# A change to a kernel

A Trainium2 kernel in Tile. Each change is traced through the code before it is run; then its result is given, and at the end why.

## The inputs

From the reference program:

~~~python
D_MODEL = 1024
BATCH = 1
SEQ = 1024
DEPTH = 4
DEC_BATCH = 8
DEC_SEQ = 4
PAST_LEN = 4096
PAGE_SIZE = 128
N_MIXERS = 3
N_LAYERS_A = (DEPTH + 2) // 3
N_LAYERS_B = (DEPTH + 1) // 3
N_LAYERS_C = DEPTH // 3
D_CONV = D_MODEL
CONV_A_WIDTH = 3
N_HEADS = 16
HEAD_DIM = D_MODEL // N_HEADS
N_KV = 2
HPG = N_HEADS // N_KV
D_ATT = N_HEADS * HEAD_DIM
CMP_BLOCK = 32
SLC_BLOCK = 64
CMP_PER_SLC = SLC_BLOCK // CMP_BLOCK
TOP_N = 16
N_LOCAL = 2
WINDOW = 512
Q_BLOCK = 32
NEG_INF = -1e30
FORCE = 1e9
D_RNN = D_MODEL
N_RG_BLOCKS = 4
RG_BLOCK = D_RNN // N_RG_BLOCKS
CONV_C_WIDTH = 4
RG_C = 8.0
ALPHA = (2 * DEPTH) ** 0.25
BETA = (8 * DEPTH) ** -0.25
LN_EPS = 1e-5
kernel_name = 'hybrid_conv_nsa_rglru_deepnorm_step'
~~~

The reference program's inputs, by name, type and shape:

~~~text
x_prompt: float32 [1, 1024, 1024]
x_sample: float32 [8, 4, 1024]
cache_nsa_kv: float32 [1, 320, 128, 4, 2, 64]
cache_nsa_win: float32 [1, 8, 512, 2, 2, 64]
state_conv_a: float32 [2, 8, 2, 1024]
state_lru_h: float32 [1, 8, 1024]
state_lru_conv: float32 [1, 8, 3, 1024]
page_table: int32 [8, 32]
ln_g: float32 [4, 1024]
ln_b: float32 [4, 1024]
a_w_in: float32 [2, 1024, 4096]
a_conv_w: float32 [2, 3, 1024]
a_w_out: float32 [2, 1024, 1024]
b_w_in: float32 [1, 1024, 2864]
b_w_cmp: float32 [1, 2, 32, 2, 64]
b_w_out: float32 [1, 1024, 1024]
c_w_in: float32 [1, 1024, 2048]
c_conv_w: float32 [1, 4, 1024]
c_conv_b: float32 [1, 1024]
c_w_a: float32 [1, 4, 256, 256]
c_b_a: float32 [1, 1024]
c_w_x: float32 [1, 4, 256, 256]
c_b_x: float32 [1, 1024]
c_lam: float32 [1, 1024]
c_w_out: float32 [1, 1024, 1024]
~~~

## The kernel

This version passes the check below. Parts that the changes do not touch are left out, as marked.

~~~python
from contextlib import ExitStack
import numpy as np
import concourse.bass as bass
import concourse.tile as tile
from concourse import mybir
F32 = mybir.dt.float32
F32R = mybir.dt.float32r
I32 = mybir.dt.int32
AF = mybir.ActivationFunctionType
ALU = mybir.AluOpType
AX = mybir.AxisListType
PSUM = bass.MemoryType.PSUM
DRAM = bass.MemoryType.DRAM
P = 128
D = 1024
NCH = 8
TP = 1024
TS = 32
T = TP + TS
TC = 352
NB, NT = 8, 4
PAST = 4096
ALPHA = 8 ** 0.25
EPS = 1e-5
BIG = 1e33
LNW = 2112
def shape_constants():
    f = np.float32
    p = np.arange(P)[:, None]
    out = {}
    a = np.arange(1024)[None] - 896
    posm = np.where(a <= p, a - p, -BIG).astype(f)
    w = np.arange(640)[None] - 512
    posw = np.where((w <= p) & (p - w < 512), w - p, -BIG).astype(f)
    c = 32 * (np.arange(60)[None] - 28) + 31
    posc = np.where(c <= p, c - p, -BIG).astype(f)
    out["posm"] = -np.concatenate([posc, posm, posw], 1)
    out["eb"] = (np.arange(60)[None] == 28 + p // 32).astype(f)
    out["m31"] = (p >= 31).astype(f)
    out["idxb"] = ((p % 4) * 8 + np.arange(8)[None]).astype(f)
    r = np.arange(P)
    s, g, t, h = r // 64, r // 32 % 2, r // 8 % 4, r % 8
    slope = (f(2.0) ** (f(-8.0) * (np.arange(1, 17).astype(f)) / f(16))).astype(f)
    srow = slope[g * 8 + h][:, None]
    n = np.arange(128)[None]
    tt = t[:, None]
    out["srow"] = srow
    out["cb"] = (srow * (PAST + tt - (32 * n + 31)).astype(f)).astype(f)
    out["di"] = (PAST + tt - 32 * n).astype(f)
    key = r[:, None] // 8 == r[None] // 8
    out["gs"] = key.astype(f)
    out["fold"] = (r[:, None] % 64 == np.arange(64)[None]).astype(f)
    ntm = np.zeros((P, 4, TS), f)
    for pr in range(4):
        kb, kt = np.arange(TS) // 4, np.arange(TS) % 4
        ok = (kb[None] == 2 * pr + s[:, None]) & (kt[None] <= tt)
        ntm[:, pr] = np.where(ok, srow * (tt - kt[None]), BIG)
    out["ntm"] = ntm.reshape(P, -1)
    u = 4 * np.arange(128)[None, None] + np.arange(4)[None, :, None]
    dist = 512 + tt[:, :, None] - u
    wb = np.where(dist < 512, srow[:, :, None] * dist, BIG).astype(f)
    out["wb"] = wb.reshape(P, 512)
    sel = np.zeros((P, 4, P), f)
    for pr in range(4):
        for row in range(P):
# ... lines 66 to 73 left out
CST, COLS = shape_constants()
SLOPES = (np.float32(2.0) ** (np.float32(-8.0) * (np.arange(1, 17).astype(np.float32)) / np.float32(16))).astype(np.float32)
R_G, R_B, R_CA, R_CC, R_CB, R_BA, R_BX, R_LAM, R_SA, R_SC, R_H = 0, 4, 8, 14, 18, 19, 20, 21, 22, 54, 78
NROWS = 86
class Trunk:
    def __init__(self, ctx, tc, io):
        self.ctx, self.tc, self.nc, self.io = ctx, tc, tc.nc, io
    def pool(self, name, bufs, stack=None, **kw):
        return (stack or self.ctx).enter_context(self.tc.tile_pool(name=name, bufs=bufs, **kw))
    def setup(self):
        nc = self.nc
        self.cp = self.pool("const", 1)
        self.wp = self.pool("w", 3)
        self.bp = self.pool("big", 17)
        self.dp = self.pool("scratch", 1, space=DRAM)
        self.pre = {}
        self.idf = self.cp.tile([P, P], F32, name="idf")
        from concourse.masks import make_identity
        make_identity(nc, self.idf)
        self.ones_m = self.cp.tile([P, P], F32, name="ones_m")
        nc.vector.memset(self.ones_m, 1.0 / D)
    def work(self, stack, nws, ncc):
        self.nwork = getattr(self, "nwork", 0) + 1
        self.ws = self.pool(f"ws{self.nwork}", nws, stack) if nws else None
        self.cc = self.pool(f"c{self.nwork}", ncc, stack)
    def small(self, stack):
        self.nsmall = getattr(self, "nsmall", 0) + 1
        return self.pool(f"l{self.nsmall}", 1, stack)
    def xt(self, dt=F32R, w=LNW):
        return self.bp.tile([P, w], dt, name="x", tag="big")
    def big(self, dt=F32, w=LNW):
        return self.bp.tile([P, w], dt, name="big", tag="big")
    def wsl(self, w=1088, dt=F32):
        return self.ws.tile([P, w], dt, name="ws", tag="ws")
    def ct(self, w=512, dt=F32):
        return self.cc.tile([P, w], dt, name="c", tag="c")
    def cst(self, name, dst):
        a, b = COLS[name]
        self.nc.sync.dma_start(dst, self.io["cst"][:, a:b])
    def params(self, pm):
        nc, io = self.nc, self.io
        self.PT = self.cp.tile([P, NCH, NROWS], F32, name="PT")
        st = self.wsl()
        for r, n, name in ((R_G, 4, "ln_g"), (R_B, 4, "ln_b"), (R_CA, 6, "a_conv_w"), (R_CC, 4, "c_conv_w"), (R_CB, 1, "c_conv_b"),
# ... lines 118 to 120 left out
            if len(a.shape) == 3:
                a = a.rearrange("a b c -> (a b) c")
            if len(a.shape) == 4:
                a = a.rearrange("a b d c -> (a b d) c")
            nc.sync.dma_start(st[r:r + n, 0:D], a)
        for h in range(2):
            ps = pm.tile([P, 4, P], F32, name="aux", tag="aux")
            for k in range(4):
                c = 4 * h + k
                nc.tensor.transpose(ps[:, k, 0:NROWS], st[0:NROWS, c * P:(c + 1) * P], self.idf[0:NROWS, 0:NROWS])
            nc.vector.tensor_copy(self.PT[:, 4 * h:4 * h + 4, :], ps[:, :, 0:NROWS])
    def par(self, c, r):
        return self.PT[:, c, r:r + 1]
    def split(self, hi, lo, src, eng_hi="act", eng_lo="dve"):
        nc = self.nc
        if eng_hi == "act":
            nc.scalar.copy(hi, src)
        else:
            nc.vector.tensor_copy(hi, src)
        e = nc.vector if eng_lo == "dve" else nc.gpsimd
        e.tensor_sub(lo, src, hi.bitcast(F32))
    def get_w(self, key, fn):
        if key not in self.pre:
            self.pre[key] = fn()
        return self.pre.pop(key)
    def fetch(self, items):
        for key, fn in items:
            self.pre[key] = fn()
    def load_w(self, src, lo="dve", small=False):
        nc = self.nc
        if small:
            w = self.wp.tile([P, LNW], F32R, name="w", tag="w")[:, 0:2048].rearrange("p (a k f) -> p a k f", a=2, k=8)
            for i in range(2):
                st = self.ct(512).rearrange("p (k f) -> p k f", k=4)
                nc.sync.dma_start(st, src[512 * i:512 * i + 512].rearrange("(k p) f -> p k f", p=P))
                self.split(w[:, 0, 4 * i:4 * i + 4], w[:, 1, 4 * i:4 * i + 4], st, "act", lo)
            return w
        st = self.wsl(1024).rearrange("p (k f) -> p k f", k=8)
        nc.sync.dma_start(st, src.rearrange("(k p) f -> p k f", p=P))
        w = self.wp.tile([P, LNW], F32R, name="w", tag="w")[:, 0:2048].rearrange("p (a k f) -> p a k f", a=2, k=8)
        self.split(w[:, 0], w[:, 1], st, "act", lo)
        return w
    def dense(self, ps, w, X, j):
        for _ in self.dense_steps(ps, w, X, slice(j * TC, (j + 1) * TC)):
            pass
    def dense_steps(self, ps, w, X, sl):
        n = 0
        for k in range(NCH):
            xh, xl = X[k][:, 0, sl], X[k][:, 1, sl]
            for a, b in ((w[:, 0, k], xh), (w[:, 0, k], xl), (w[:, 1, k], xh)):
                self.nc.tensor.matmul(ps, a, b, start=n == 0, stop=n == 23)
                n += 1
            if k % 2:
                yield
    def view2(self, t):
        return t[:, 0:2 * T].rearrange("p (a n) -> p a n", a=2)
    def mm(self, pm):
        return pm.tile([P, 512], F32, name="mm", tag="mm")
    def aux(self, pm, dt=F32):
        return pm.tile([P, 512], dt, name="aux", tag="aux")
    def load_x(self, pm):
        nc, io = self.nc, self.io
        X = [self.view2(self.xt()) for _ in range(NCH)]
        toks = [(i * P, P) for i in range(8)] + [(TP, TS)]
        tiles = []
        for i, (t0, n) in enumerate(toks):
# ... lines 187 to 193 left out
        for grp in (toks[0:3], toks[3:6], toks[6:9]):
# ... lines 195 to 201 left out
    def out_phase(self, pm, wsrc, U, X, ln, lp, res=None, spill=None, final=None, nxt=()):
# ... lines 203 to 207 left out
        stat = lp.tile([P, 3, 24], F32, name="stat")
        W = {}
        order = [(c, j) for c in range(5) for j in range(3)] + [(c, j) for j in range(3) for c in (5, 6, 7)]
        PIECES = ((0, 0), (P, 0), (224, 32))
        def norm(j):
# ... lines 213 to 229 left out
            RB = []
# ... lines 231 to 288 left out
    def put_rows(self, pm, SC, n, dests):
        nc = self.nc
        rows = self.wsl(D)
        for h in range(2):
            ps = self.aux(pm)
            for k in range(4):
                nc.tensor.transpose(ps[0:n, k * P:(k + 1) * P], SC[:, 4 * h + k, 0:n], self.idf)
            nc.vector.tensor_copy(rows[0:n, h * 512:(h + 1) * 512], ps[0:n, :])
        for a, b, dst in dests:
            nc.sync.dma_start(dst, rows[a:b, 0:D])
    def layer_a(self, pm, a, X, lp, side=None):
        nc, io = self.nc, self.io
        stt = nc.vector.scalar_tensor_tensor
        win = io["a_w_in"][a]
        U = [None] * NCH
        SC = lp.tile([P, NCH, 36], F32, name="SC")
# ... lines 305 to 356 left out
    def first_a(self, a):
        win = self.io["a_w_in"][a]
        return [(("a", a, w, 0), lambda w=w: self.load_w(win[:, w * D:w * D + P])) for w in (0, 2, 3)]
    def softplus(self, lp):
        nc = self.nc
        t = lp.tile([P, 12, NCH], F32, name="sp")
        lam = self.PT[:, :, R_LAM]
        x, n, r, e, f, c, m, acc = (t[:, i] for i in range(8))
# ... lines 365 to 400 left out
    def layer_c(self, pm, X, lp):
        nc, io = self.nc, self.io
        stt = nc.vector.scalar_tensor_tensor
        win = io["c_w_in"][0]
        SC = lp.tile([P, NCH, 36], F32, name="SC")
        sp, hb = self.softplus(lp)
        U = [None] * NCH
        def conv_in(n):
            ucs = []
            for c in (2 * n, 2 * n + 1):
                W = self.get_w(("c", c), lambda: self.load_w(win[:, c * P:(c + 1) * P]))
# ... lines 412 to 441 left out
        def gates(n, ucs):
# ... lines 443 to 445 left out
            wax = self.wp.tile([P, LNW], F32R, name="w", tag="w")[:, 0:2048].rearrange("p (a w k f) -> p a w k f", a=2, w=2, k=2)
# ... lines 447 to 491 left out
        def gate_out(n, h2):
            for i in range(2):
                c = 2 * n + i
                W = self.load_w(win[:, D + c * P:D + (c + 1) * P])
# ... lines 496 to 506 left out
        prev = None
# ... lines 508 to 517 left out
    def first_c(self):
        win = self.io["c_w_in"][0]
        return [(("c", c), lambda c=c: self.load_w(win[:, c * P:(c + 1) * P])) for c in (0, 1)]
# ... lines 521 to 524 left out
        state = {}
# ... lines 526 to 544 left out
    def cache_setup(self):
        nc, io = self.nc, self.io
        self.raw = self.dp.tile([NB, P, 32, 256], F32, name="raw")
        self.kcd = self.dp.tile([P, NB, 256], F32, name="kcd")
        pt = self.cp.tile([P, NB], I32, name="pt")
        src = io["page_table"].rearrange("b p -> p b")
        for q in range(4):
            nc.sync.dma_start(pt[q::4, :], src)
        ptf, ix = self.cp.tile([P, NB], F32, name="ptf"), self.cp.tile([P, NB], F32, name="ix")
        nc.vector.tensor_copy(ptf, pt)
        self.cst("idxb", ix)
        idf, idx = self.cp.tile([P, NB, 8], F32, name="idf8"), self.cp.tile([P, NB, 8], I32, name="idx8")
# ... lines 557 to 562 left out
    def compress_part(self, b0):
        nc, io = self.nc, self.io
        acc = self.wsl(1024).rearrange("p (b f) -> p b f", b=4)
        for jg in range(8):
# ... lines 567 to 570 left out
            for b in range(b0, b0 + 4):
                G = self.big()[:, 0:2048]
# ... lines 573 to 587 left out
    def kv_weights(self, half, k2):
        nc = self.nc
        c0, nw = D + 384 * half, 384 + 48 * half
        pool, tag = (self.wp, "w") if k2 < 3 else (self.bp, "big")
        w = pool.tile([P, LNW], F32R, name=tag, tag=tag)[:, 0:4 * nw].rearrange("p (a k f) -> p a k f", a=2, k=2)
        st = self.wsl(2 * nw).rearrange("p (k f) -> p k f", k=2)
        nc.sync.dma_start(st, self.io["b_w_in"][0][k2 * 256:(k2 + 1) * 256, c0:c0 + nw].rearrange("(k p) f -> p k f", p=P))
        self.split(w[:, 0], w[:, 1], st, "act", "dve")
        return w
    def first_b(self):
        win = self.io["b_w_in"][0]
        return [(("q", c), lambda c=c: self.load_w(win[:, c * P:(c + 1) * P])) for c in range(3)]
    def q_stack(self, q, ps, c, sl, n):
        nc = self.nc
        g = c // 4
        rh, rl = slice(64 * g, 64 * g + 64), slice(64 - 64 * g, 128 - 64 * g)
        for hl in range(2):
            sc = -0.125 / float(SLOPES[2 * c + hl])
            src = ps[64 * hl:64 * hl + 64, 0:n]
            nc.scalar.activation(q[rh, hl, sl], src, AF.Copy, scale=sc)
            nc.vector.scalar_tensor_tensor(out=q[rl, hl, sl], in0=src, scalar=sc, in1=q[rh, hl, sl].bitcast(F32), op0=ALU.mult, op1=ALU.subtract)
    def q_tile(self):
        return self.big(F32R)[:, 0:2048].rearrange("p (a n) -> p a n", a=2)
    def b_queries(self, pm, X, bs):
        nc = self.nc
        win = self.io["b_w_in"][0]
        QS = bs.tile([P, NCH, TS], F32, name="QS")
        q0 = self.q_tile()
        for c in range(NCH):
            W = self.get_w(("q", c), lambda: self.load_w(win[:, c * P:(c + 1) * P]))
# ... lines 618 to 628 left out
    def b_project(self, pm, X, bs, ds, side):
        nc, io = self.nc, self.io
        K = [self.big(F32R).rearrange("p (g n) -> p g n", g=2) for _ in range(2)]
        KL = self.big(F32R).rearrange("p (b n) -> p b n", b=2)
        V = [self.big(F32R)[:, 0:2048].rearrange("p (g t f) -> p g t f", g=2, t=8) for _ in range(2)]
        VC = bs.tile([32, 2, P], F32R, name="VC")
        KN = ds.tile([P, 2, 2, TS], F32R, name="KN")
        VN = ds.tile([32, 2, 2, P], F32R, name="VN")
        G = bs.tile([P, 8, 48], F32, name="G")
        GS = ds.tile([P, 48], F32, name="GSm")
# ... lines 639 to 641 left out
        eb = ds.tile([P, 60], F32, name="eb")
        self.cst("eb", eb)
        m31 = ds.tile([P, 1], F32, name="m31")
# ... lines 645 to 650 left out
        def put_k(br, ps, g0, n):
            off = 32 if br == 0 else 0
            for g in range(2):
                kd = K[br]
                r0, r1 = slice(64 * g, 64 * g + 64), slice(64 - 64 * g, 128 - 64 * g)
                sl = slice(g0, g0 + n)
                nc.scalar.copy(kd[r0, g, sl], ps[r0, 0:n])
                nc.scalar.copy(kd[r1, g, sl], ps[r0, 0:n])
                nc.vector.tensor_sub(KL[r0, br, sl], ps[r0, 0:n], kd[r0, g, sl].bitcast(F32))
        for half in range(2):
# ... lines 661 to 733 left out
    def scores(self, ps, QB, ks, pr, n):
        m = 0
        for s in range(2):
            kh, kl = ks[s]
            for a, k in ((0, kh), (0, kl), (1, kh)):
                self.nc.tensor.matmul(ps[:, 0:n], QB[:, a, 2 * pr + s], k, start=m == 0, stop=m == 5)
                m += 1
    def decode_gates(self, pm, B, bs):
        nc = self.nc
        ghm = bs.tile([P, 16], F32, name="ghm")
# ... lines 744 to 746 left out
        gm = bs.tile([32, 48], F32, name="gm")
        nc.vector.tensor_copy(gm, B["GS"][96:128])
        GR = bs.tile([P, 4, 3], F32, name="GR")
# ... lines 750 to 762 left out
    def decode_prepare(self, pm, QS, bs):
        nc, io = self.nc, self.io
        ts = nc.vector.tensor_scalar
        srow = bs.tile([P, 1], F32, name="srow")
# ... lines 767 to 769 left out
        QB = self.big(F32R)[:, 0:2048].rearrange("p (a b m) -> p a b m", a=2, b=NB)
# ... lines 771 to 786 left out
        PC, DM = pcd[:, 0], pcd[:, 1]
        st = bs.tile([P, 4, 24], F32, name="dst")
# ... lines 789 to 819 left out
    def decode_scores(self, pm, B, bs, pr, out):
        nc, io, Dc = self.nc, self.io, self.Dc
        QB, GR, KN = Dc["QB"], Dc["GR"], B["KN"]
        st = bs.tile([P, 32], F32, name="st", tag="st", bufs=2)
        SN = bs.tile([P, 96], F32, name="SN", tag="SN", bufs=2)
# ... lines 825 to 827 left out
        def keys(srcs):
            k = self.wp.tile([P, LNW], F32R, name="w", tag="w")[:, 0:2048].rearrange("p (s a n) -> p s a n", s=2, a=2)
            for s in range(2):
                tp = self.aux(pm)
                for i in range(4):
                    nc.tensor.transpose(tp[:, i * P:(i + 1) * P], srcs[s][i], self.idf)
                self.split(k[:, s, 0], k[:, s, 1], tp, "act", "dve")
            return [(k[:, s, 0], k[:, s, 1]) for s in range(2)]
        S = [self.xt(F32)[:, 0:2048].rearrange("p (g f) -> p g f", g=4) for _ in range(2)]
# ... lines 837 to 850 left out
        SW = self.ct(512)
# ... lines 852 to 887 left out
        out.update(S=S, SN=SN, SW=SW, wr=wr)
        yield
    def decode_values(self, pm, B, bs, pr, A, OS):
        nc, Dc = self.nc, self.Dc
        VN = B["VN"]
        S, SN, SW, wr = A["S"], A["SN"], A["SW"], A["wr"]
        fold = bs.tile([P, 64], F32, name="fold", tag="fold", bufs=1)
        self.cst("fold", fold)
        O = [pm.tile([P, 512], F32, name="oo", tag="oo")[:, 0:256] for _ in range(2)]
        cnt = [0, 0]
        total = 32 + 1 + 4 + 2
        def pv(ws, vs, n=P):
            k = len(ws)
            tp = self.aux(pm)
            for i, w in enumerate(ws):
                nc.tensor.transpose(tp[0:n, i * P:(i + 1) * P], w, self.idf)
            pt = self.wsl(1024, F32R)[:, 0:k * 256].rearrange("p (i s a r) -> p i s a r", i=k, s=2, a=2)
            src = tp[0:n, 0:k * P].rearrange("p (i s r) -> p i s r", i=k, s=2)
            nc.scalar.copy(pt[0:n, :, :, 0, :], src)
            nc.vector.tensor_sub(pt[0:n, :, :, 1, :], src, pt[0:n, :, :, 0, :].bitcast(F32))
            for i in range(k):
                for s in range(2):
                    nc.tensor.matmul(O[s], pt[0:n, i, s].rearrange("p a r -> p (a r)"), vs[s][i], start=cnt[s] == 0, stop=cnt[s] == total - 1)
                    cnt[s] += 1
        def vsplit(src):
            out = [[], []]
            for s in range(2):
                v = self.wsl(1024, F32R).rearrange("p (j a f) -> p j a f", j=4, a=2)
                self.split(v[:, :, 0], v[:, :, 1], src[:, s], "act" if s else "dve", "pool")
                out[s] = [v[:, i].rearrange("p a f -> p (a f)") for i in range(4)]
            return out
# ... lines 919 to 945 left out
        for g in range(2):
            for par in range(2):
                for s in range(2):
                    b = 2 * pr + s
                    src = ps[64 * g:64 * g + 64, s * 64 + 32 * g:s * 64 + 32 * g + 32].rearrange("p (t h) -> p t h", t=4)[:, :, par::2]
                    dst = OS[64 * par:64 * par + 64, 4 * g:4 * g + 4, 4 * b:4 * b + 4].rearrange("p c t -> p t c")
                    nc.vector.tensor_copy(dst, src)
        yield
    def decode(self, pm, B, bs, OS):
        prev = None
        for pr in range(5):
            A = {}
            sg = self.decode_scores(pm, B, bs, pr, A) if pr < 4 else iter(())
            vg = self.decode_values(pm, B, bs, pr - 1, prev, OS) if prev is not None else iter(())
            while True:
                a, b = next(sg, 0), next(vg, 0)
                if a == 0 and b == 0:
                    break
            prev = A
    def prompt_attention(self, ctx, B, X, q0, OS, ud, bs):
        nc = self.nc
        K, KL, V, VC, G = B["K"], B["KL"], B["V"], B["VC"], B["G"]
        win = self.io["b_w_in"][0]
        psS = self.pool("psS", 2, ctx, space=PSUM)
        psT = self.pool("psT", 2, ctx, space=PSUM)
        psO = self.pool("psO", 1, ctx, space=PSUM)
        psD = self.pool("psD", 1, ctx, space=PSUM)
        zd = self.dp.tile([NCH, P, T], F32, name="zd")
        pp = self.pool("att", 1, ctx)
        posm = self.big()[:, 0:1724]
        self.cst("posm", posm)
        C0, S0, W0 = 0, 60, 60 + 1024
        ring = [self.big(), self.wp.tile([P, LNW], F32, name="w", tag="w")]
        ring += [pp.tile([P, 1696], F32, name=f"pr{i}") for i in range(NRING - 2)]
        NR = len(ring)
        Q = {0: q0}
        def smax(h, i, S):
            g, hl = h // 8, h % 2
            kr = slice(64 * g, 64 * g + 64)
            q = Q[h // 2]
            n = (i + 1) * P
            W = min(n, 640)
            w0 = n - W
            qs, qh = q[:, hl, i * P:(i + 1) * P], q[kr, hl, i * P:(i + 1) * P]
            sl = float(SLOPES[h])
            def mm(o, br, a, b):
                nc.tensor.matmul(o, qs, K[br][:, g, a:b], start=True, stop=False)
                nc.tensor.matmul(o, qh, KL[kr, br, a:b], start=False, stop=True)
            A = psS.tile([P, 2, 512], F32, name="A")
            wide = n + 32 > 512
            if not wide:
                mm(A[:, 0, 0:n + 32], 0, 0, n + 32)
                csl, ssl, bsl = A[:, 0, 0:32], A[:, 0, 32:32 + n], posm[:, S0 + 1024 - n:S0 + 1024]
                out = S[:, 32:32 + n]
            else:
                w = n // 2
                c0 = 32 if w + 32 <= 512 else 0
                mm(A[:, 0, 0:c0 + w], 0, 32 - c0, 32 + w)
                mm(A[:, 1, 0:w], 0, 32 + w, 32 + n)
                f = A.rearrange("p a b -> p (a b)")
                ssl = f[:, c0:c0 + 2 * (512 - c0)].rearrange("p (a b) -> p a b", a=2)[:, :, 0:w]
                csl = A[:, 0, 0:32]
                bsl = posm[:, S0 + 1024 - n:S0 + 1024].rearrange("p (a b) -> p a b", a=2)
                out = S[:, 32:32 + n].rearrange("p (a b) -> p a b", a=2)
            yield
            Bq = psS.tile([P, 2, 512], F32, name="A")
            if W <= 512:
                mm(Bq[:, 0, 0:W], 1, w0, n)
                wsl, wbs, wout = Bq[:, 0, 0:W], posm[:, W0 + 640 - W:W0 + 640], S[:, 1056:1056 + W]
            else:
                mm(Bq[:, 0, 0:320], 1, w0, w0 + 320)
                mm(Bq[:, 1, 0:320], 1, w0 + 320, n)
                wsl, wbs, wout = Bq[:, :, 0:320], posm[:, W0:W0 + 640].rearrange("p (a b) -> p a b", a=2), S[:, 1056:1696].rearrange("p (a b) -> p a b", a=2)
            if wide and c0 == 0:
                mm(Bq[:, 0, 320:352], 0, 0, 32)
                csl = Bq[:, 0, 320:352]
            yield
            st = bs.tile([P, 9], F32, name="ast", tag="ast", bufs=4)
            def ttr(o, a, b, k):
                nc.vector.tensor_tensor_reduce(out=o, in0=a, in1=b, scale=sl, scalar=3e38, op0=ALU.add, op1=ALU.min, accum_out=st[:, k:k + 1])
            ttr(out, ssl, bsl, 1)
            ttr(S[:, 0:32], csl, posm[:, C0 + 28 - 4 * i:C0 + 60 - 4 * i], 0)
            ttr(wout, wsl, wbs, 2)
            yield
            parts = ((1, 32, n), (0, 0, 32), (2, 1056, W))
            for k, a, m in parts:
                nc.scalar.activation(S[:, a:a + m], S[:, a:a + m], AF.Exp, bias=st[:, k:k + 1], scale=-1.0, accum_out=st[:, 3 + k:4 + k])
            nc.vector.reciprocal(st[:, 6:9], st[:, 3:6])
            for k, a, m in parts:
                nc.gpsimd.tensor_scalar(S[:, a:a + m], S[:, a:a + m], G[:, i, 16 * k + h:16 * k + h + 1], st[:, 6 + k:7 + k], op0=ALU.mult, op1=ALU.mult)
            yield
        O2 = psO.tile([P, 2, 256], F32, name="O")
        def pv_groups(i0):
            full = [(0, 0)] + [(1, kb) for kb in range(i0 + 1)] + [(2, kb) for kb in range(max(0, i0 - 3), i0 + 1)]
            slots = []
            for ty, kb in full:
                slots += [(ty, kb, 0), (ty, kb, 1)]
            slots += [(1, i0 + 1, 1), (2, i0 + 1, 1)] + ([(2, i0 - 4, 0)] if i0 >= 4 else [])
            return slots, [slots[a:a + 4] for a in range(0, len(slots), 4)]
        def pv(unit, h, i0, Ss, OF):
            g, par = h // 8, h % 2
            O = O2[:, unit % 2]
            slots, groups = pv_groups(i0)
            total = 2 * len({(ty, kb) for ty, kb, _ in slots})
            done = [0]
            def mm(grp, H, L):
                i = 0
                while i < len(grp):
                    ty, kb, qi = grp[i]
                    two = i + 1 < len(grp) and grp[i + 1][:2] == (ty, kb)
                    w = 2 if two else 1
                    kk = 32 if ty == 0 else P
                    v = VC[:, g] if ty == 0 else V[ty - 1][:, g, kb]
                    o0 = 0 if two else qi
                    for M in (H, L):
                        nc.tensor.matmul(O[:, o0 * P:(o0 + w) * P], v[0:kk], M[0:kk, i * P:(i + w) * P], start=done[0] == 0, stop=done[0] == total - 1,
                                         skip_group_check=True)
                        done[0] += 1
                    i += w
            queue = []
            for grp in groups:
                n = len(grp) * P
                tp = psT.tile([P, 512], F32, name="T")
                for b, (ty, kb, qi) in enumerate(grp):
                    S = Ss[qi]
                    if ty == 0:
                        src = S[:, 0:P]
                    elif ty == 1:
                        src = S[:, 32 + kb * P:32 + (kb + 1) * P]
                    else:
                        o = 1056 + kb * P - max(0, (i0 + qi + 1) * P - 640)
                        src = S[:, o:o + P]
                    nc.tensor.transpose(tp[:, b * P:(b + 1) * P], src, self.idf)
                H, L = self.ct(512, F32R), self.ct(512, F32R)
                nc.scalar.copy(H[:, 0:n], tp[:, 0:n])
                nc.vector.tensor_sub(L[:, 0:n], tp[:, 0:n], H[:, 0:n].bitcast(F32))
                queue.append((grp, H, L))
                if len(queue) > PVLAG:
                    mm(*queue.pop(0))
                yield
            for x in queue:
                mm(*x)
            rs = slice(64 * par, 64 * par + 64)
            nc.scalar.copy(OF[rs, 256:512], O[64:128])
            nc.vector.tensor_add(OF[rs, 0:256], O[0:64], OF[rs, 256:512])
            yield
        def emit_u(c, t0, n, o, z):
            nc.gpsimd.tensor_mul(o, o, z)
            u = (self.ct(512, F32R) if n > TS else bs.tile([P, 64], F32R, name="us", tag="us", bufs=2)).rearrange("p (a n) -> p a n", a=2)
            self.split(u[:, 0], u[:, 1], o, "act", "pool")
            nc.sync.dma_start(ud[c][:, :, t0:t0 + n].bitcast(F32), u.bitcast(F32))
        jobs = [("z", 0)] + [x for c in range(1, NCH) for x in (("q", c), ("z", c))]
        Wn = {}
        def weight(k):
            if k < len(jobs) and k not in Wn:
                ty, c = jobs[k]
                Wn[k] = self.load_w(win[:, (1840 if ty == "z" else 0) + c * P:(1840 if ty == "z" else 0) + (c + 1) * P], "pool", small=True)
        def projections():
            for k, (ty, c) in enumerate(jobs):
                weight(k)
                weight(k + 1)
                if ty == "q":
                    Q[c] = self.q_tile()
                for j in range(3):
                    ps = psD.tile([P, 512], F32, name="D")[:, 0:TC]
                    sl = slice(j * TC, (j + 1) * TC)
                    for i, _ in enumerate(self.dense_steps(ps, Wn[k], X, sl)):
                        if i == 3:
                            if ty == "q":
                                self.q_stack(Q[c], ps, c, slice(j * TC, min((j + 1) * TC, TP)), TC if j < 2 else 320)
                            else:
                                th = self.ct(TC)
                                nc.scalar.activation(th, ps, AF.Tanh, scale=0.5)
                                nc.vector.scalar_tensor_tensor(out=th, in0=th, scalar=1.0, in1=ps, op0=ALU.add, op1=ALU.mult)
                                nc.sync.dma_start(zd[c][:, sl], th)
                                if j == 2:
                                    emit_u(c, TP, TS, OS[:, c], th[:, 320:352])
                        yield
                state["jobs"] = k + 1
        state = {"jobs": 0, "acc": 0.0}
        proj = projections()
        def fill(x):
            state["acc"] += x
            while state["acc"] >= 1:
                next(proj, None)
                state["acc"] -= 1
        def need(k):
            while state["jobs"] < k:
                next(proj)
        units = [(2 * c + hl, i0) for c in range(NCH) for i0 in (0, 2, 4, 6) for hl in range(2)]
        OFs = {}
        def run_pv(k):
            h, i0 = units[k]
            if h % 2 == 0:
                OFs[h // 2, i0] = self.ct(512)
            OF = OFs[h // 2, i0]
            yield from pv(k, h, i0, [ring[(2 * k + q) % NR][:, 0:1696] for q in range(2)], OF)
            if h % 2:
                c = h // 2
                need(2 * c + 1)
                z = self.ct(256)
                nc.sync.dma_start(z, zd[c][:, i0 * P:(i0 + 2) * P])
                emit_u(c, i0 * P, 256, OF[:, 0:256], z)
        prev, pvg = None, iter(())
        left = 0
        for t in range(2 * len(units) + NR + 1):
            k = (t - NR + 1) // 2
            if (t - NR + 1) % 2 == 0 and 0 <= k < len(units):
                pvg = run_pv(k)
                left = len(pv_groups(units[k][1])[1]) + 1
                half = left // 2
            if t < 2 * len(units):
                h, i0 = units[t // 2]
                need(2 * (h // 2))
                cur = smax(h, i0 + t % 2, ring[t % NR])
                next(cur)
            else:
                cur = None
            if prev is not None:
                next(prev)
            todo = half if left and (t - NR + 1) % 2 == 0 else left
            a = (todo + 1) // 2
            for _ in range(a):
                next(pvg, None)
                fill(FILL / 4)
            if cur is not None:
                next(cur)
            fill(FILL / 2)
            for _ in range(todo - a):
                next(pvg, None)
            left -= todo
            if left <= 0:
                for _ in pvg:
                    pass
            if cur is not None:
                next(cur)
            prev = cur
    def layer_b(self, X, stack, bs):
        nc = self.nc
        ud = self.dp.tile([NCH, P, 2, T], F32R, name="ud")
        OS = bs.tile([P, NCH, TS], F32, name="OS")
        side = self.compress_part(4)
        with ExitStack() as c1:
            ds = self.small(c1)
            with ExitStack() as c2:
                self.work(c2, 3, 8)
                pm = Banks(self.pool("pm_b", 1, c2, space=PSUM), {"mm": 5, "aux": 3})
                QS, q0 = self.b_queries(pm, X, ds)
                B = self.b_project(pm, X, bs, ds, side)
                for _ in side:
                    pass
                for _ in self.decode_prepare(pm, QS, ds):
                    pass
                self.decode_gates(pm, B, ds)
            with ExitStack() as c2:
                self.work(c2, 4, 5)
                pm = Banks(self.pool("pm_d", 1, c2, space=PSUM), {"mm": 2, "aux": 4, "oo": 2})
                self.decode(pm, B, ds, OS)
        X = [self.view2(self.xt()) for _ in range(NCH)]
        for c in range(NCH):
            nc.sync.dma_start(X[c].bitcast(F32), self.xs[c].bitcast(F32))
        with ExitStack() as c2:
            self.work(c2, 0, 8)
            self.prompt_attention(c2, B, X, q0, OS, ud, bs)
        self.work(stack, 3, 8)
        U = []
        for c in range(NCH):
            u = self.view2(self.big(F32R))
            nc.sync.dma_start(u.bitcast(F32), ud[c].bitcast(F32))
            U.append(u)
        return U
NRING, PVLAG, FILL = 4, 1, 1.7
class Banks:
    def __init__(self, pool, bufs):
        self.pool, self.bufs = pool, bufs
    def tile(self, shape, dtype, name, tag):
        return self.pool.tile(shape, dtype, name=name, tag=tag, bufs=self.bufs[tag])
def trunk(ctx, tc, io, layers="ABCA"):
    k = Trunk(ctx, tc, io)
    k.setup()
    def banks(stack, name):
        return Banks(k.pool(name, 1, stack, space=PSUM), {"mm": 5, "aux": 3})
    done = len(layers)
    fin = layers[-1]
    xd = k.dp.tile([NCH, P, T], F32, name="xd")
    k.xs = k.dp.tile([NCH, P, 2, T], F32R, name="xs")
    with ExitStack() as c1:
        lp = k.small(c1)
        k.work(c1, 5, 7)
        pm = banks(c1, "pm_0")
        X = k.load_x(pm)
# ... lines 1237 to 1241 left out
        if layers[0] == "A":
            U = k.layer_a(pm, 0, X, lp, side)
# ... lines 1244 to 1253 left out
    if "B" in layers:
        with ExitStack() as c1:
            lp = k.small(c1)
            U = k.layer_b(X, c1, lp)
            pm = banks(c1, "pm_1")
            X = [k.view2(k.xt()) for _ in range(NCH)]
# ... lines 1260 to 1263 left out
    if "C" in layers:
        with ExitStack() as c1:
# ... lines 1266 to 1268 left out
            U = k.layer_c(pm, X, lp)
# ... lines 1270 to 1273 left out
    with ExitStack() as c1:
# ... lines 1275 to 1277 left out
        U = k.layer_a(pm, 1, X, lp)
        k.out_phase(pm, io["a_w_out"][1], U, X, 3, lp, final=k.make_final(pm))
_INS = ["x_prompt", "x_sample", "cache_nsa_kv", "cache_nsa_win", "state_conv_a", "state_lru_h", "state_lru_conv", "page_table",
        "ln_g", "ln_b", "a_w_in", "a_conv_w", "a_w_out", "b_w_in", "b_w_cmp", "b_w_out",
        "c_w_in", "c_conv_w", "c_conv_b", "c_w_a", "c_b_a", "c_w_x", "c_b_x", "c_lam", "c_w_out"]
_OUTS = [("y_prompt", (1, 1024, 1024)), ("y_sample", (8, 4, 1024)), ("conv_a_prompt", (2, 1, 2, 1024)), ("conv_a_sample", (2, 8, 2, 1024)),
# ... lines 1284 to 1287 left out
def kernel(**inputs):
# ... lines 1289 to 1292 left out
    for name in _INS:
        a = np.ascontiguousarray(inputs[name])
        arrays[f"in_{name}"] = a
        io[name] = nc.dram_tensor(f"in_{name}", a.shape, mybir.dt.from_np(a.dtype), kind="ExternalInput").ap()
    arrays["in_cst"] = CST
    io["cst"] = nc.dram_tensor("in_cst", CST.shape, F32, kind="ExternalInput").ap()
    for name, shape in _OUTS:
        io["o_" + name] = nc.dram_tensor(f"out_{name}", shape, F32, kind="ExternalOutput").ap()
# ... lines 1301 to 1306 left out
~~~

## The check

Each version is built for the chip and then run in the instruction-level simulator with its race detector on. The run must end, and the outputs must be finite and agree with the reference within bounds. A version can fail by a data race, a semaphore race, a deadlock, NaN or inf, wrong values, a read of memory that it has not written, or a refusal by the build. The simulator fills memory that was never written with NaN and refuses most reads of bytes that still belong to an earlier tile. Tile gives a tile its slot at its first write; tiles of one tag take their slots in the order in which the code first writes them, while other ready work may be reordered; a deadlock over slots is found when the kernel is built.

## Change 1, to the kernel above

~~~diff
--- before.py
+++ after.py
@@ -34,7 +34,7 @@
     posw = np.where((w <= p) & (p - w < 512), w - p, -BIG).astype(f)
     c = 32 * (np.arange(60)[None] - 28) + 31
     posc = np.where(c <= p, c - p, -BIG).astype(f)
-    out["posm"] = -np.concatenate([posc, posm, posw], 1)
+    out["posm"] = -np.concatenate([posc, posw[:, 0:320], posm], 1)
     out["eb"] = (np.arange(60)[None] == 28 + p // 32).astype(f)
     out["m31"] = (p >= 31).astype(f)
     out["idxb"] = ((p % 4) * 8 + np.arange(8)[None]).astype(f)
@@ -146,14 +146,14 @@
     def fetch(self, items):
         for key, fn in items:
             self.pre[key] = fn()
-    def load_w(self, src, lo="dve", small=False):
+    def load_w(self, src, lo="dve", piece=None):
         nc = self.nc
-        if small:
+        if piece is not None:
             w = self.wp.tile([P, LNW], F32R, name="w", tag="w")[:, 0:2048].rearrange("p (a k f) -> p a k f", a=2, k=8)
-            for i in range(2):
-                st = self.ct(512).rearrange("p (k f) -> p k f", k=4)
-                nc.sync.dma_start(st, src[512 * i:512 * i + 512].rearrange("(k p) f -> p k f", p=P))
-                self.split(w[:, 0, 4 * i:4 * i + 4], w[:, 1, 4 * i:4 * i + 4], st, "act", lo)
+            for i in range(4):
+                st = piece(256).rearrange("p (k f) -> p k f", k=2)
+                nc.sync.dma_start(st, src[256 * i:256 * i + 256].rearrange("(k p) f -> p k f", p=P))
+                self.split(w[:, 0, 2 * i:2 * i + 2], w[:, 1, 2 * i:2 * i + 2], st, "act", lo)
             return w
         st = self.wsl(1024).rearrange("p (k f) -> p k f", k=8)
         nc.sync.dma_start(st, src.rearrange("(k p) f -> p k f", p=P))
@@ -972,14 +972,22 @@
         psD = self.pool("psD", 1, ctx, space=PSUM)
         zd = self.dp.tile([NCH, P, T], F32, name="zd")
         pp = self.pool("att", 1, ctx)
-        posm = self.big()[:, 0:1724]
+        C0, W0, S0 = 0, 60, 60 + 320
+        NPOS = S0 + 1024
+        slot = [self.big(), self.big(), self.wp.tile([P, LNW], F32, name="w", tag="w")]
+        posm = slot[0][:, 0:NPOS]
         self.cst("posm", posm)
-        C0, S0, W0 = 0, 60, 60 + 1024
-        ring = [self.big(), self.wp.tile([P, LNW], F32, name="w", tag="w")]
+        ring = [t[:, 0:1696] for t in slot[1:]]
+        rest = [slot[0][:, NPOS + i * TC:NPOS + (i + 1) * TC] for i in range(2)] + [t[:, 1696:1696 + TC] for t in slot[1:]]
+        state = {"rest": 0, "jobs": 0, "acc": 0.0}
+        def piece(n=TC):
+            state["rest"] += 1
+            return rest[state["rest"] % len(rest)][:, 0:n]
         ring += [pp.tile([P, 1696], F32, name=f"pr{i}") for i in range(NRING - 2)]
         NR = len(ring)
         Q = {0: q0}
         def smax(h, i, S):
+            need(h // 2 * 2)
             g, hl = h // 8, h % 2
             kr = slice(64 * g, 64 * g + 64)
             q = Q[h // 2]
@@ -993,9 +1001,10 @@
                 nc.tensor.matmul(o, qh, KL[kr, br, a:b], start=False, stop=True)
             A = psS.tile([P, 2, 512], F32, name="A")
             wide = n + 32 > 512
+            pos = posm[:, S0 + 1024 - n:S0 + 1024]
             if not wide:
                 mm(A[:, 0, 0:n + 32], 0, 0, n + 32)
-                csl, ssl, bsl = A[:, 0, 0:32], A[:, 0, 32:32 + n], posm[:, S0 + 1024 - n:S0 + 1024]
+                csl, ssl, bsl = A[:, 0, 0:32], A[:, 0, 32:32 + n], pos
                 out = S[:, 32:32 + n]
             else:
                 w = n // 2
@@ -1005,101 +1014,110 @@
                 f = A.rearrange("p a b -> p (a b)")
                 ssl = f[:, c0:c0 + 2 * (512 - c0)].rearrange("p (a b) -> p a b", a=2)[:, :, 0:w]
                 csl = A[:, 0, 0:32]
-                bsl = posm[:, S0 + 1024 - n:S0 + 1024].rearrange("p (a b) -> p a b", a=2)
+                bsl = pos.rearrange("p (a b) -> p a b", a=2)
                 out = S[:, 32:32 + n].rearrange("p (a b) -> p a b", a=2)
-            yield
-            Bq = psS.tile([P, 2, 512], F32, name="A")
-            if W <= 512:
-                mm(Bq[:, 0, 0:W], 1, w0, n)
-                wsl, wbs, wout = Bq[:, 0, 0:W], posm[:, W0 + 640 - W:W0 + 640], S[:, 1056:1056 + W]
-            else:
-                mm(Bq[:, 0, 0:320], 1, w0, w0 + 320)
-                mm(Bq[:, 1, 0:320], 1, w0 + 320, n)
-                wsl, wbs, wout = Bq[:, :, 0:320], posm[:, W0:W0 + 640].rearrange("p (a b) -> p a b", a=2), S[:, 1056:1696].rearrange("p (a b) -> p a b", a=2)
-            if wide and c0 == 0:
-                mm(Bq[:, 0, 320:352], 0, 0, 32)
-                csl = Bq[:, 0, 320:352]
             yield
             st = bs.tile([P, 9], F32, name="ast", tag="ast", bufs=4)
             def ttr(o, a, b, k):
                 nc.vector.tensor_tensor_reduce(out=o, in0=a, in1=b, scale=sl, scalar=3e38, op0=ALU.add, op1=ALU.min, accum_out=st[:, k:k + 1])
             ttr(out, ssl, bsl, 1)
-            ttr(S[:, 0:32], csl, posm[:, C0 + 28 - 4 * i:C0 + 60 - 4 * i], 0)
+            if not (wide and c0 == 0):
+                ttr(S[:, 0:32], csl, posm[:, C0 + 28 - 4 * i:C0 + 60 - 4 * i], 0)
+            yield
+            Bq = psS.tile([P, 2, 512], F32, name="A")
+            if W <= 512:
+                mm(Bq[:, 0, 0:W], 1, w0, n)
+                wsl, wbs, wout = Bq[:, 0, 0:W], pos, S[:, 1056:1056 + W]
+            else:
+                mm(Bq[:, 0, 0:320], 1, w0, w0 + 320)
+                mm(Bq[:, 1, 0:320], 1, w0 + 320, n)
+                wsl, wout = Bq[:, :, 0:320], S[:, 1056:1696].rearrange("p (a b) -> p a b", a=2)
+                wbs = slot[0][:, W0:W0 + 2048].rearrange("p (a b) -> p a b", a=2)[:, :, 0:320]
+            if wide and c0 == 0:
+                mm(Bq[:, 0, 320:352], 0, 0, 32)
+                csl = Bq[:, 0, 320:352]
+            yield
+            if wide and c0 == 0:
+                ttr(S[:, 0:32], csl, posm[:, C0 + 28 - 4 * i:C0 + 60 - 4 * i], 0)
             ttr(wout, wsl, wbs, 2)
             yield
-            parts = ((1, 32, n), (0, 0, 32), (2, 1056, W))
-            for k, a, m in parts:
+            def fin(k, a, m):
                 nc.scalar.activation(S[:, a:a + m], S[:, a:a + m], AF.Exp, bias=st[:, k:k + 1], scale=-1.0, accum_out=st[:, 3 + k:4 + k])
+            fin(1, 32, n)
+            yield
+            fin(0, 0, 32)
+            fin(2, 1056, W)
+            yield
             nc.vector.reciprocal(st[:, 6:9], st[:, 3:6])
-            for k, a, m in parts:
+            for k, a, m in ((0, 0, 32), (1, 32, n), (2, 1056, W)):
                 nc.gpsimd.tensor_scalar(S[:, a:a + m], S[:, a:a + m], G[:, i, 16 * k + h:16 * k + h + 1], st[:, 6 + k:7 + k], op0=ALU.mult, op1=ALU.mult)
             yield
         O2 = psO.tile([P, 2, 256], F32, name="O")
-        def pv_groups(i0):
-            full = [(0, 0)] + [(1, kb) for kb in range(i0 + 1)] + [(2, kb) for kb in range(max(0, i0 - 3), i0 + 1)]
-            slots = []
-            for ty, kb in full:
-                slots += [(ty, kb, 0), (ty, kb, 1)]
-            slots += [(1, i0 + 1, 1), (2, i0 + 1, 1)] + ([(2, i0 - 4, 0)] if i0 >= 4 else [])
-            return slots, [slots[a:a + 4] for a in range(0, len(slots), 4)]
-        def pv(unit, h, i0, Ss, OF):
-            g, par = h // 8, h % 2
+        def pv_groups(i):
+            blocks = [(0, 0)] + [(1, kb) for kb in range(i + 1)] + [(2, kb) for kb in range(max(0, i - 4), i + 1)]
+            slots = [(ty, kb, hl) for ty, kb in blocks for hl in range(2)]
+            return [slots[a:a + 4] for a in range(0, len(slots), 4)]
+        queue = []
+        def pop():
+            if queue:
+                queue.pop(0)()
+        def pv(unit):
+            c, i = units[unit]
+            g = c // 4
+            Ss = [ring[(2 * unit + q) % NR] for q in range(2)]
             O = O2[:, unit % 2]
-            slots, groups = pv_groups(i0)
-            total = 2 * len({(ty, kb) for ty, kb, _ in slots})
+            groups = pv_groups(i)
+            total = sum(len(x) for x in groups)
             done = [0]
             def mm(grp, H, L):
-                i = 0
-                while i < len(grp):
-                    ty, kb, qi = grp[i]
-                    two = i + 1 < len(grp) and grp[i + 1][:2] == (ty, kb)
-                    w = 2 if two else 1
+                for x in range(0, len(grp), 2):
+                    ty, kb, _ = grp[x]
                     kk = 32 if ty == 0 else P
                     v = VC[:, g] if ty == 0 else V[ty - 1][:, g, kb]
-                    o0 = 0 if two else qi
                     for M in (H, L):
-                        nc.tensor.matmul(O[:, o0 * P:(o0 + w) * P], v[0:kk], M[0:kk, i * P:(i + w) * P], start=done[0] == 0, stop=done[0] == total - 1,
-                                         skip_group_check=True)
+                        nc.tensor.matmul(O, v[0:kk], M[0:kk, x * P:(x + 2) * P], start=done[0] == 0, stop=done[0] == total - 1)
                         done[0] += 1
-                    i += w
-            queue = []
+                if grp is groups[-1]:
+                    OF = self.ct(512, F32R)
+                    o, t = OF[:, 0:P].bitcast(F32), OF[0:64, 256:512].bitcast(F32)
+                    nc.scalar.copy(t, O[64:128])
+                    for hl in range(2):
+                        nc.vector.tensor_add(o[64 * hl:64 * hl + 64], O[0:64, hl * P:(hl + 1) * P], t[:, hl * P:(hl + 1) * P])
+                    need(2 * c + 1)
+                    z = piece(P)
+                    nc.sync.dma_start(z, zd[c][:, i * P:(i + 1) * P])
+                    emit_u(c, i * P, P, o, z, OF[:, P:256], OF[:, 0:P])
             for grp in groups:
                 n = len(grp) * P
                 tp = psT.tile([P, 512], F32, name="T")
-                for b, (ty, kb, qi) in enumerate(grp):
-                    S = Ss[qi]
+                for b, (ty, kb, hl) in enumerate(grp):
+                    S = Ss[hl]
                     if ty == 0:
                         src = S[:, 0:P]
                     elif ty == 1:
                         src = S[:, 32 + kb * P:32 + (kb + 1) * P]
                     else:
-                        o = 1056 + kb * P - max(0, (i0 + qi + 1) * P - 640)
-                        src = S[:, o:o + P]
+                        x = 1056 + kb * P - max(0, (i + 1) * P - 640)
+                        src = S[:, x:x + P]
                     nc.tensor.transpose(tp[:, b * P:(b + 1) * P], src, self.idf)
                 H, L = self.ct(512, F32R), self.ct(512, F32R)
                 nc.scalar.copy(H[:, 0:n], tp[:, 0:n])
                 nc.vector.tensor_sub(L[:, 0:n], tp[:, 0:n], H[:, 0:n].bitcast(F32))
-                queue.append((grp, H, L))
+                queue.append(lambda grp=grp, H=H, L=L: mm(grp, H, L))
                 if len(queue) > PVLAG:
-                    mm(*queue.pop(0))
+                    pop()
                 yield
-            for x in queue:
-                mm(*x)
-            rs = slice(64 * par, 64 * par + 64)
-            nc.scalar.copy(OF[rs, 256:512], O[64:128])
-            nc.vector.tensor_add(OF[rs, 0:256], O[0:64], OF[rs, 256:512])
-            yield
-        def emit_u(c, t0, n, o, z):
+        def emit_u(c, t0, n, o, z, hi, lo):
             nc.gpsimd.tensor_mul(o, o, z)
-            u = (self.ct(512, F32R) if n > TS else bs.tile([P, 64], F32R, name="us", tag="us", bufs=2)).rearrange("p (a n) -> p a n", a=2)
-            self.split(u[:, 0], u[:, 1], o, "act", "pool")
-            nc.sync.dma_start(ud[c][:, :, t0:t0 + n].bitcast(F32), u.bitcast(F32))
+            self.split(hi, lo, o, "act", "pool")
+            for a, t in ((0, hi), (1, lo)):
+                nc.sync.dma_start(ud[c][:, a, t0:t0 + n].bitcast(F32), t.bitcast(F32))
         jobs = [("z", 0)] + [x for c in range(1, NCH) for x in (("q", c), ("z", c))]
         Wn = {}
         def weight(k):
             if k < len(jobs) and k not in Wn:
                 ty, c = jobs[k]
-                Wn[k] = self.load_w(win[:, (1840 if ty == "z" else 0) + c * P:(1840 if ty == "z" else 0) + (c + 1) * P], "pool", small=True)
+                Wn[k] = self.load_w(win[:, (1840 if ty == "z" else 0) + c * P:(1840 if ty == "z" else 0) + (c + 1) * P], "pool", piece)
         def projections():
             for k, (ty, c) in enumerate(jobs):
                 weight(k)
@@ -1114,72 +1132,38 @@
                             if ty == "q":
                                 self.q_stack(Q[c], ps, c, slice(j * TC, min((j + 1) * TC, TP)), TC if j < 2 else 320)
                             else:
-                                th = self.ct(TC)
+                                th = piece()
                                 nc.scalar.activation(th, ps, AF.Tanh, scale=0.5)
                                 nc.vector.scalar_tensor_tensor(out=th, in0=th, scalar=1.0, in1=ps, op0=ALU.add, op1=ALU.mult)
                                 nc.sync.dma_start(zd[c][:, sl], th)
                                 if j == 2:
-                                    emit_u(c, TP, TS, OS[:, c], th[:, 320:352])
+                                    us = bs.tile([P, 2, TS], F32R, name="us", tag="us", bufs=2)
+                                    emit_u(c, TP, TS, OS[:, c], th[:, 320:352], us[:, 0], us[:, 1])
                         yield
                 state["jobs"] = k + 1
-        state = {"jobs": 0, "acc": 0.0}
         proj = projections()
-        def fill(x):
-            state["acc"] += x
-            while state["acc"] >= 1:
-                next(proj, None)
-                state["acc"] -= 1
         def need(k):
             while state["jobs"] < k:
                 next(proj)
-        units = [(2 * c + hl, i0) for c in range(NCH) for i0 in (0, 2, 4, 6) for hl in range(2)]
-        OFs = {}
-        def run_pv(k):
-            h, i0 = units[k]
-            if h % 2 == 0:
-                OFs[h // 2, i0] = self.ct(512)
-            OF = OFs[h // 2, i0]
-            yield from pv(k, h, i0, [ring[(2 * k + q) % NR][:, 0:1696] for q in range(2)], OF)
-            if h % 2:
-                c = h // 2
-                need(2 * c + 1)
-                z = self.ct(256)
-                nc.sync.dma_start(z, zd[c][:, i0 * P:(i0 + 2) * P])
-                emit_u(c, i0 * P, 256, OF[:, 0:256], z)
-        prev, pvg = None, iter(())
-        left = 0
-        for t in range(2 * len(units) + NR + 1):
-            k = (t - NR + 1) // 2
-            if (t - NR + 1) % 2 == 0 and 0 <= k < len(units):
-                pvg = run_pv(k)
-                left = len(pv_groups(units[k][1])[1]) + 1
-                half = left // 2
-            if t < 2 * len(units):
-                h, i0 = units[t // 2]
-                need(2 * (h // 2))
-                cur = smax(h, i0 + t % 2, ring[t % NR])
-                next(cur)
-            else:
-                cur = None
-            if prev is not None:
-                next(prev)
-            todo = half if left and (t - NR + 1) % 2 == 0 else left
-            a = (todo + 1) // 2
-            for _ in range(a):
-                next(pvg, None)
-                fill(FILL / 4)
-            if cur is not None:
-                next(cur)
-            fill(FILL / 2)
-            for _ in range(todo - a):
-                next(pvg, None)
-            left -= todo
-            if left <= 0:
-                for _ in pvg:
-                    pass
-            if cur is not None:
-                next(cur)
-            prev = cur
+        units = [(c, i) for c in range(NCH) for i in ORD]
+        ev = []
+        for k, (c, i) in enumerate(units):
+            for hl in range(2):
+                t = 2 * k + hl
+                gen = smax(2 * c + hl, i, ring[t % NR])
+                ev += [(t + x, gen) for x in TCUR] + [(t + 1 + x, gen) for x in TPREV]
+            gen = pv(k)
+            n = len(pv_groups(i))
+            ev += [(2 * k + PVA + PVB * x / n, gen) for x in range(n)]
+        nf = 12 * len(jobs)
+        ev += [(x * FSPAN / nf, proj) for x in range(nf)]
+        ev.sort(key=lambda e: e[0])
+        for t, g in ev:
+            next(g, None)
+        while queue:
+            pop()
+        for _ in proj:
+            pass
     def layer_b(self, X, stack, bs):
         nc = self.nc
         ud = self.dp.tile([NCH, P, 2, T], F32R, name="ud")
@@ -1205,7 +1189,7 @@
         for c in range(NCH):
             nc.sync.dma_start(X[c].bitcast(F32), self.xs[c].bitcast(F32))
         with ExitStack() as c2:
-            self.work(c2, 0, 8)
+            self.work(c2, 0, 9)
             self.prompt_attention(c2, B, X, q0, OS, ud, bs)
         self.work(stack, 3, 8)
         U = []
@@ -1214,7 +1198,9 @@
             nc.sync.dma_start(u.bitcast(F32), ud[c].bitcast(F32))
             U.append(u)
         return U
-NRING, PVLAG, FILL = 4, 1, 1.7
+NRING, PVLAG, PVA, PVB, FSPAN = 4, 2, 2.5, 1.6, 120
+ORD = (0, 1, 2, 3, 4, 5, 6, 7)
+TCUR, TPREV = (0.0, 0.15, 0.35, 0.7), (0.1, 0.4, 0.45)
 class Banks:
     def __init__(self, pool, bufs):
         self.pool, self.bufs = pool, bufs
~~~

### Trace

1. Hunks in order.
 - `shape_constants`: `posm` is now `[posc 60 | posw[:, 0:320] | posm 1024]`, 1404 columns.
 - `load_w`: `small` becomes `piece`; four staging loads of 256 columns replace two of 512 from tag "c".
 - `prompt_attention` head: `slot` holds two "big" tiles and one "w" tile; their tails become four scratch regions in `rest`, and `state` moves up.
 - `smax`: calls `need`, has 7 yields, and reads its bias from other columns.
 - `pv`: a unit is now two heads of one query block; the queue is shared across units, the O matmuls lose `skip_group_check`, and the tail moves into `mm`.
 - `emit_u`: takes hi and lo, issues two DMAs; `us` is reshaped.
 - Driver: a sorted event list replaces the step loop.
 - `work(c2, 0, 9)`: one more "c" slot; new constants.

2. Bias columns. Does `pos` replace the window mask when `W <= 512`? Then n is 128 to 512 and W = n. The old slice was the last W columns of posw, w from 128-W to 127. There p-w is at most 127+384 = 511, so the 512 cut never acts, and the values equal the last n columns of posm. For W = 640, `slot[0][:, W0:W0+2048]` viewed (2, 1024) and cut to 320 gives columns 60..380 (posw[0:320]) and 1084..1404. The second starts at posm offset 704, a = -192..127, the same as posw[320:640], with p-w at most 319. Column 2108 is inside 2112. The masks agree.

3. Scratch regions. `rest` is slot[0] 1404..1756 and 1756..2108, then 1696..2048 of the other two. ring slices end at 1696 and posm at 1404, so nothing overlaps. Can a region be handed out again before its value is used? `load_w` does DMA and split at once; `th` is activated, multiplied, sent and used in `emit_u` with no yield; `z = piece(P)` comes after `need`, and is consumed directly. No value survives a yield, and Tile orders later overwrites of the same bytes after earlier reads.

4. Weight staging shapes. `piece(256)` viewed `[P, 2, 128]`, source rows 256*i as two groups of 128, targets `2*i:2*i+2` for i = 0..3 fill all eight k. Matches.

5. Slots. Big: X 8, K 2, KL 1, V 2, q0, slot 2 make 16; Q[1] is the 17th. Q[c] is first written around t = 16c-9.3 (using the counts of step 8), while Q[c-2] was last read near 16c-16.6, so its slot is free in code order. "w": w0 is first written after its first staging load, then slot[2] by the third piece, then w1: three. w2 comes after the last use of w0. No cycle.

6. "c" tiles. At most three queued H/L pairs are live, 6 tiles, plus OF: 7 of 9. Every tile that must be freed has its last access earlier in the code. No slot deadlock.

7. smax order. The nexts come at t+0, .15, .35, .7, 1.1, 1.4, 1.45: seven nexts for seven yields, the last emitting the gpsimd scaling. A is read at .15, Bq written at .35 and read at .7. For n = 1024, c0 = 0 and `csl` lives in Bq, with its `ttr` after Bq; otherwise it is read from A before Bq. `ast` has 4 buffers against two or so live. pv(k) begins at 2k+2.5, after smax 2k+1 ended at 2k+2.45. Ring slot reuse starts at 2k+4.15; the last pv event lies below 2k+4.1. The producer and consumer order holds.

8. `need` and exhaustion. Could `next(proj)` raise StopIteration inside pv? Each job yields 12 times; job count 15 is set only on the 181st next, which also ends the generator, so `need(15)` would raise if it made that call. There are 180 proj events, at 2x/3. For c = 0 the last group of unit 0 is popped at 4.5+1.6/3 = 5.03 (two groups in unit 0, PVLAG 2, second event of unit 1). Events x = 0..7 gave 8 nexts; `need(1)` wants 13 and adds 5. From then on the count leads by 5. At 16c+5.03 it is 24c+8+5 = 24c+13, exactly what job 2c requires. For c = 7: 176+5 = 181, the last made by the event at 116.67 before 117.03, through `next(g, None)`. So `need(15)` finds 15 already. The smax need, 24c+1, is met by 24c+5. No exception, by an exact margin.

9. O accumulation. `pv_groups(0)` has 6 slots, (4, 2); i = 7 has 28, seven groups. Lengths are even and each pair shares ty and kb, so `M[.., x*P:(x+2)*P]` holds both heads. Matmuls number two per pair, equal to `total`; start and stop fall right. Does a start clear another open group in the shared bank? The Trainium skill's PSUM page warns that a second `first_mm` clears bits bank-wide. Here the FIFO queue ends unit k, including stop, before unit k+1 starts, so only a finished half is affected and its data stay. Thus `skip_group_check` is not needed for overlapping groups. Reads of one half beside writes of the other are same-bank pairs that Tile serializes.

10. Window offsets: for i = 5, kb starts at 1, x = 1056+128-128 = 1056. For i = 4 kb starts at 0 with shift 0. Correct.

11. Tail. `t` is partitions 0..63, columns 256..512, copied by ScalarE from `O[64:128]`. tensor_add takes one PSUM input and one SBUF input, both starting at partition 0, and writes partition 0 or 64: legal per the PSUM page, which limits VectorE to one PSUM tensor. `o` then has head 2c+hl at rows 64*hl. GpSimd multiplies SBUF only. In `split`, lo is exactly the bytes of src: ScalarE reads src first into hi, then GpSimd's subtraction replaces each element in place at the same index. hi and lo occupy disjoint columns 128..256 and 0..128. Both DMAs write `ud[c][:, a, ..]`; the eight blocks plus TS cover all T. `zd` is written before it is read since `need(2*c + 1)` precedes the DMA.

12. PSUM: psS 2x2 banks, psT 2, psO 1, psD 1: eight, unchanged. SBUF: att 13568 plus "c" 18432 is 32000 bytes over the common pools. The earlier scope of layer B needs ws 12288 plus "c" 16384 plus at least 4020 of ds (QS 1024, KN 512, VN 2048, GSm 192, eb 240, m31 4), 32692, over the same common pools, and that fits. The growth therefore fits.

13. Left-out lines: `COLS` is built in the unseen part of `shape_constants`; the verdict does not rest on it beyond the name lookup. No printed remaining call uses `small=True` or FILL.

14. No fault found. The riskiest new access is the project generator's last step through `need`, closed by the event count of step 8; next is the reuse of ring slots, closed by `PVA + PVB` ending below 4.15. The forecast is that the version passes.

Verdict before the run: it passes the check (chance of passing: 86 in 100).

### Result

The version passed the check.

## Why change 1 passed

A near version produced NaN or inf:

~~~text
NonfiniteError: dt.float32@big_17366_set+352:[[2112, 128], [1, 352]]_acted has 24448 nonfinite elements, 54.26136363636363%
~~~

From that version to this one:

~~~diff
--- before.py
+++ after.py
@@ -988,4 +988,5 @@
         Q = {0: q0}
         def smax(h, i, S):
+            need(h // 2 * 2)
             g, hl = h // 8, h % 2
             kr = slice(64 * g, 64 * g + 64)
@@ -1146,34 +1147,18 @@
                 next(proj)
         units = [(c, i) for c in range(NCH) for i in ORD]
-        prev, pvg, left = None, iter(()), 0
-        nt = 2 * len(units)
-        for t in range(nt + NR + 1):
-            ev = []
-            k, r = divmod(t - NR + 1, 2)
-            if r == 0 and 0 <= k < len(units):
-                pvg = pv(k)
-                left = len(pv_groups(units[k][1]))
-                todo = left // 2
-            else:
-                todo = left
-            left -= todo
-            ev += [((x + PV0) / todo, pvg) for x in range(todo)]
-            if t < nt:
-                c, i = units[t // 2]
-                need(2 * c)
-                cur = smax(2 * c + t % 2, i, ring[t % NR])
-                ev += [(x, cur) for x in TCUR]
-            else:
-                cur = None
-            if prev is not None:
-                ev += [(x, prev) for x in TPREV]
-            state["acc"] += FILLS[units[min(t, nt - 1) // 2][1]]
-            nf = int(state["acc"])
-            state["acc"] -= nf
-            ev += [((x + .5) / nf, proj) for x in range(nf)]
-            ev.sort(key=lambda e: e[0])
-            for _, g in ev:
-                next(g, None)
-            prev = cur
+        ev = []
+        for k, (c, i) in enumerate(units):
+            for hl in range(2):
+                t = 2 * k + hl
+                gen = smax(2 * c + hl, i, ring[t % NR])
+                ev += [(t + x, gen) for x in TCUR] + [(t + 1 + x, gen) for x in TPREV]
+            gen = pv(k)
+            n = len(pv_groups(i))
+            ev += [(2 * k + PVA + PVB * x / n, gen) for x in range(n)]
+        nf = 12 * len(jobs)
+        ev += [(x * FSPAN / nf, proj) for x in range(nf)]
+        ev.sort(key=lambda e: e[0])
+        for t, g in ev:
+            next(g, None)
         while queue:
             pop()
@@ -1205,5 +1190,5 @@
             nc.sync.dma_start(X[c].bitcast(F32), self.xs[c].bitcast(F32))
         with ExitStack() as c2:
-            self.work(c2, 0, 8)
+            self.work(c2, 0, 9)
             self.prompt_attention(c2, B, X, q0, OS, ud, bs)
         self.work(stack, 3, 8)
@@ -1214,6 +1199,6 @@
             U.append(u)
         return U
-NRING, PVLAG, PV0 = 4, 2, 0.5
-FILLS, ORD = (1.5,) * 8, (0, 4, 2, 6, 1, 5, 3, 7)
+NRING, PVLAG, PVA, PVB, FSPAN = 4, 2, 2.5, 1.6, 120
+ORD = (0, 1, 2, 3, 4, 5, 6, 7)
 TCUR, TPREV = (0.0, 0.15, 0.35, 0.7), (0.1, 0.4, 0.45)
 class Banks:
~~~

The easiest thing to break is ring reuse. Unit k+2 writes the slots unit k still transposes from, and Tile keeps code order, so reading too late in the code gives wrong data and no race. Here the last `pv(k)` event is below 2k + `PVA` + `PVB` = 2k+4.1; the first write to that slot, smax(2k+4)'s second `next`, falls at 2k+4.15. Normalising ends at 2k+2.45, before 2.5. The kernel before the change finished `pvg` before the third `next(cur)`, which held its score writes.

The near version spread the second half of `pv(k)` over step 2k+4 at `(x + PV0) / todo`. For `todo` 3 the last group ran at .83, after the new `ttr(wout, ...)` at .7. With its `ORD`, block 6's raw scores overwrote block 4's last window group, and block 7's overwrote block 5's. Their diagonal columns hold about slope x 1e33 in every row but the last: tokens 512 to 638 and 640 to 766. In columns 352 to 703 that is 127 + 64 = 191 columns; 191 x 128 = 24448, the message's count. The squares likely overflow in a later normalisation. The deciding rule, program order of slot reads and writes, comes from the code.

On a chip. No chip run of this version is shown, and a pass in the simulator leaves that open.

The trace in hindsight. The forecast was right. Step 7 decided it, with "Ring slot reuse starts at 2k+4.15; the last pv event lies below 2k+4.1". No step of it fails. Recounted: 181 generator steps against 180 events plus 5 extra; 24c+13 for `need(2*c + 1)`; `Q[c]` first written near 16c-9.3; 32000 against 32692 bytes. Step 14 ranks the generator count above the ring, while the near run broke at the ring. Step 12 rested partly on common pools whose lines are not all printed, and step 13 on the unseen `COLS` code. The pass settles both for the build and the simulator.

To carry over. When a generator schedule is rewritten over a reused ring, compare the time of the last read of a slot with the next occupant's first write to the same columns, including the fractional offsets; Tile orders by code and will not repair a late read.
